# A change to a kernel

A Trainium2 kernel in Tile for eight cores. Each change is traced through the code before it is run; then its result is given, and at the end why.

## The inputs

From the reference program:

~~~python
D_MODEL = 2048
BATCH = 1
SEQ = 256
DEPTH = 1
CHUNK = 64
Q_BLOCK = 128
ROPE_THETA = 10000.0
EPS = 1e-6
DA_HEADS = 8
DA_HEAD_DIM = 128
DA_V_DIM = 2 * DA_HEAD_DIM
DA_QK_WIDTH = DA_HEADS * 2 * DA_HEAD_DIM
DA_WIDTH = DA_HEADS * DA_V_DIM
RW_HEAD_DIM = 64
RW_HEADS = D_MODEL // RW_HEAD_DIM
RW_WIDTH = RW_HEADS * RW_HEAD_DIM
RW_DECAY_RANK = max(32, int(round(math.sqrt(D_MODEL) * 1.8 / 32)) * 32)
RW_AAA_RANK = max(32, int(round(math.sqrt(D_MODEL) * 1.8 / 32)) * 32)
RW_GATE_RANK = max(32, int(round(0.6 * D_MODEL ** 0.8 / 32)) * 32)
RW_GN_EPS = 1e-5 * RW_HEAD_DIM
RW_TOTAL = 3 * RW_WIDTH + RW_DECAY_RANK + RW_AAA_RANK + RW_GATE_RANK
D_FF = -(-8 * D_MODEL // (3 * 256)) * 256
OFF_DA_Q = 0
OFF_DA_K = OFF_DA_Q + DA_QK_WIDTH
OFF_DA_V = OFF_DA_K + DA_QK_WIDTH
OFF_RW = OFF_DA_V + DA_WIDTH
OFF_GATE = OFF_RW + RW_TOTAL
N_IN = OFF_GATE + 2 * D_MODEL
kernel_name = "hybrid_diffattn_rwkv7_gated_block"
~~~

The reference program's inputs, by name, type and shape, before any split over the cores:

~~~text
x: bfloat16 [1, 256, 2048]
w_in: bfloat16 [1, 2048, 16832]
b_gate: bfloat16 [1, 4096]
g_mix_pre: bfloat16 [1, 2048]
g_mix_post: bfloat16 [1, 2048]
g_ffn_pre: bfloat16 [1, 2048]
g_ffn_post: bfloat16 [1, 2048]
da_lambda_q: bfloat16 [1, 2, 128]
da_lambda_k: bfloat16 [1, 2, 128]
da_subln_g: bfloat16 [1, 256]
rw_mu: bfloat16 [1, 6592]
rw_w0: bfloat16 [1, 2048]
rw_w_up: bfloat16 [1, 96, 2048]
rw_a0: bfloat16 [1, 2048]
rw_a_up: bfloat16 [1, 96, 2048]
rw_g_up: bfloat16 [1, 256, 2048]
rw_k_k: bfloat16 [1, 2048]
rw_k_a: bfloat16 [1, 2048]
rw_r_k: bfloat16 [1, 32, 64]
rw_ln_w: bfloat16 [1, 2048]
rw_ln_b: bfloat16 [1, 2048]
w_branch_a: bfloat16 [1, 2048, 2048]
w_branch_b: bfloat16 [1, 2048, 2048]
w_out: bfloat16 [1, 2048, 2048]
w_ffn_in: bfloat16 [1, 2048, 11264]
w_ffn_out: bfloat16 [1, 5632, 2048]
~~~

## The kernel

This version passes the check below. Parts that the changes do not touch are left out, as marked.

~~~python
import math
import numpy as np
import ml_dtypes
import concourse.bass as bass
from concourse import mybir
from contextlib import ExitStack
ACT = mybir.ActivationFunctionType
ALU = mybir.AluOpType
AX = mybir.AxisListType
BF = mybir.dt.bfloat16
F32 = mybir.dt.float32
ALL8 = ("core_a", "core_b", "hbm")
def input_shard_spec():
    c3 = (None, None, ALL8)
    c2 = (None, ALL8)
    return {
        "w_branch_a": c3, "w_branch_b": c3, "w_out": (None, ALL8, None), "w_ffn_out": c3,
        "rw_w_up": c3, "rw_a_up": c3, "rw_g_up": c3,
        "rw_w0": c2, "rw_a0": c2, "rw_k_k": c2, "rw_k_a": c2,
        "rw_r_k": (None, ALL8, None), "rw_ln_w": c2, "rw_ln_b": c2,
        "g_ffn_post": c2,
    }
# ... lines 23 to 49 left out
def kernel(tc, ins, outs):
    nc = tc.nc
    V, S, G, PE, SY = nc.vector, nc.scalar, nc.gpsimd, nc.tensor, nc.sync
    out = outs[0]
    mm = PE.matmul
    P = 128
    with tc.sbuf_pool(name="cst", bufs=1) as cp, \
# ... lines 57 to 61 left out
        def acc_tile(name):
            return pacc.tile([P, 2, 256], F32, name=name, tag="acc")
        def rw_tile(name, shape=(P, 512), dt=F32):
            return prw.tile(list(shape), dt, name=name, tag="rw")
        def at_tile(name, shape=(P, 512), dt=F32):
            return pat.tile(list(shape), dt, name=name, tag="at")
# ... lines 68 to 72 left out
        xt = p1.tile([P, 2, 2048], BF, name="xt", tag="big")
        LOW = ap.tile([P, 8, 256], BF, name="LOW", tag="LOW")
        cont = ap.tile([P, 4096], BF, name="cont", tag="cont")
# ... lines 76 to 79 left out
        OA = ap.tile([P, 2, 8, 256], BF, name="OA", tag="OA")
        NW = 8
        def wtile(name):
            return wp.tile([P, 16, 256], BF, name=name, tag="w", bufs=NW)
        data, offs = _consts()
        cst_d = nc.inline_tensor(data, name="cst_tab")
        cst = cp.tile([P, data.shape[1]], BF, name="cst")
        def C(n):
            o, w = offs[n]
            return cst[:, o:o + w]
        pra = p1.tile([16, 128], BF, name="pra")
        prm = p1.tile([P, 128], BF, name="prm")
        prm2 = p1.tile([36, 128], BF, name="prm2")
        pT2 = cp.tile([P, 36], F32, name="pT2")
        onesb = cp.tile([P, 128], BF, name="onesb")
# ... lines 95 to 100 left out
        S.dma_start(out=cst[:, 0:128], in_=cst_d[:, 0:128])
# ... lines 102 to 105 left out
        W = ins["w_in"][0].rearrange("(k p) c -> p k c", p=P)
        wlow = ap.tile([P, 16, 128], BF, name="wlow", tag="wl")
        for i in range(2):
            SY.dma_start(out=wlow[:, i * 8:i * 8 + 8, :], in_=W[:, i * 8:i * 8 + 8, bass.ds(pid * 56 + 12288, 128)])
        def load_w_dyn(name, off, pieces=2):
            t = wtile(name)
            n = 16 // pieces
            for i in range(pieces):
                SY.dma_start(out=t[:, i * n:(i + 1) * n, :],
                             in_=W[:, i * n:(i + 1) * n, bass.ds(pid * 256 + off, 256)])
            return t
        def vrow(r, apv, n):
            G.dma_start(out=prm[r:r + n, :], in_=apv.rearrange("(r c) -> r c", c=128))
        for j, o in ((48, 0), (50, 2048), (52, 4096)):
            SY.dma_start(out=prm[j:j + 2, :], in_=ins["rw_mu"][0, bass.ds(pid * 256 + o, 256)].rearrange("(r c) -> r c", c=128))
        SY.dma_start(out=prm[72:73, 0:56], in_=ins["rw_mu"][0, bass.ds(pid * 56 + 6144, 56)].rearrange("(r c) -> r c", r=1))
# ... lines 122 to 135 left out
        SY.dma_start(out=wup[0:56, 0, :], in_=wu[0:56, :])
        SY.dma_start(out=wup[0:40, 1, :], in_=wu[56:96, :])
        SY.dma_start(out=aup[40:56, 0, :], in_=au[0:16, :])
        SY.dma_start(out=aup[0:56, 1, :], in_=au[16:72, :])
        SY.dma_start(out=aup[0:24, 2, :], in_=au[72:96, :])
        SY.dma_start(out=cst[:, 128:768], in_=cst_d[:, 128:768])
        eye = C("eye")
        onesf = cp.tile([P, 128], F32, name="onesf")
        V.memset(onesf[:], 1.0)
        kcon = cp.tile([P, 4], F32, name="kcon")
# ... lines 146 to 149 left out
        mhalf = cp.tile([P, 16], F32, name="mhalf")
# ... lines 151 to 153 left out
        if True:
            sem_i = [0]
            def bcast(dst, src, pattern, acquire):
                s = cc.sems[sem_i[0]]
                sem_i[0] += 1
                inc = cc.remote_dma_broadcast_einops(dst, src, remote_sem=s, repeat=pattern)
                cc.wait_inc(s, inc, acquire=[acquire])
            man = ExitStack()
            man.enter_context(tc.manual_schedule(engines={mybir.EngineType.PE, mybir.EngineType.Activation, mybir.EngineType.DVE}))
            xg = p1.tile([P, 16, 256], BF, name="xg", tag="xg")
            gmT = cp.tile([P, 16], F32, name="gmT")
            S.preload_act_table_set("natural_log_exp_and_others")
            warm = at_tile("warm")
            def spin(n):
                for _ in range(n):
                    mm(warm[:, 0:128], onesb[:], onesb[:], start=True, stop=True)
            spin(22)
            pT = cp.tile([P, 128], F32, name="pT")
            def pv(j):
                return pT[:, j:j + 1]
            ss = cp.tile([P, 2], F32, name="ss")
            ss4 = cp.tile([P, 2, 4], F32, name="ss4")
            rstd = cp.tile([P, 2], F32, name="rstd")
            tsrc = {}
            KB = (0, 1, 2, 3)
            KO = [kb * 4 + i for kb in KB for i in range(4)]
# ... lines 180 to 182 left out
            for i, kb in enumerate(KB):
# ... lines 184 to 189 left out
                for t in range(2):
                    junk = p1.tile([P, 1024], BF, name="junk", tag="junk")
# ... lines 192 to 202 left out
            dg = cp.tile([P, 2, 128], F32, name="dg", tag="dg")
            def proj(ps, w, c0, lo=0, hi=16):
                for i in range(lo, hi):
                    k = KO[i]
                    mm(ps, w[:, k, c0:c0 + 128], xg[:, k, :], start=i == 0, stop=i == 15)
# ... lines 208 to 216 left out
            dp = cp.tile([P, 32], F32, name="dp")
# ... lines 218 to 221 left out
            rbc = cp.tile([P, 256], F32, name="rbc")
            V.tensor_copy(rbc[:], rps[:])
            def dv(j):
                return dp[:, j:j + 1]
            def shift_mix(dst, ps, mu, om, n=P, pm=None):
                pb = tp.tile([P, 258], BF, name="pb", bufs=3)
                pm = pm or tp.tile([P, 256], BF, name="pm", bufs=3)
                G.memset(pb[:, 1:2], 0.0)
                V.tensor_tensor(pb[:, 2:258], ps, rbc[:], ALU.mult)
                V.tensor_scalar(pm[:], pb[:, 1:257], mu, None, ALU.mult)
                return V.scalar_tensor_tensor(dst, pb[0:n, 2:258], om[0:n], pm[0:n, :], ALU.mult, ALU.add)
            lowx = ap.tile([64, 256], BF, name="lowx")
            shift_mix(lowx[:], lps[:], pv(72), dv(6), 64, cp.tile([P, 256], BF, name="pml", tag="gpost"))
            bcast(LOW[0:64], lowx[:], "R p f -> S p R f", LOW[:])
            gpost = cp.tile([P, 256], BF, name="gpost", tag="gpost")
# ... lines 237 to 240 left out
            lam_t = p1a.tile([P, 4, 128], BF, name="lam_t")
# ... lines 242 to 247 left out
            xow = ap.tile([32, 2048], BF, name="xow", tag="wl")
# ... lines 249 to 253 left out
            def load_w_st(name, src):
                t = wtile(name)
                sv = src.rearrange("(k p) c -> p k c", p=P)
                for i in range(2):
                    SY.dma_start(out=t[:, i * 8:(i + 1) * 8, :], in_=sv[:, i * 8:(i + 1) * 8, :])
                return t
# ... lines 260 to 266 left out
            FI = ins["w_ffn_in"][0].rearrange("(k p) c -> p k c", p=P)
# ... lines 268 to 281 left out
            rx = p1.tile([P, 2, 256], BF, name="rx")
            kx = p1.tile([P, 2, 256], BF, name="kx")
            vx = p1.tile([P, 2, 256], BF, name="vx")
            thl = p1a.tile([P, 2, 256], BF, name="thl")
            kk = p1a.tile([P, 512], BF, name="kk", tag="kk")
            sq = p1.tile([P, 512], BF, name="sq", tag="sq")
# ... lines 288 to 296 left out
            thw = p1a.tile([P, 512], F32, name="thw", tag="thw")
            tha = p1a.tile([P, 512], BF, name="tha", tag="tha")
# ... lines 299 to 318 left out
            nn = p1.tile([P, 512], F32, name="nn", tag="nn")
# ... lines 320 to 323 left out
            L = p1a.tile([P, 512], F32, name="L", tag="L")
# ... lines 325 to 327 left out
            rn = p1a.tile([P, 512], BF, name="rn", tag="rn")
            Gp = p1.tile([P, 512], BF, name="Gp", tag="Gp")
            Gm = p1.tile([P, 512], BF, name="Gm")
            Gx = p1.tile([P, 512], BF, name="Gx", tag="Gx")
            GC = cp.tile([P, 8], F32, name="GC")
# ... lines 333 to 338 left out
            pr = p1.tile([P, 1024], BF, name="pr", tag="junk")[:, 0:516].rearrange("p (a b) -> p a b", a=2)
            def evac_r(f, a):
                G.memset(pr[:, f, 1:2], 0.0)
                V.tensor_tensor(pr[:, f, 2:258], a[:, 0, :], rbc[:], ALU.mult)
            Kz = p1.tile([P, 2, 512], BF, name="Kz")
            Bz = p1.tile([P, 2, 512], BF, name="Bz")
            G.memset(Bz[:], 0.0)
            G.memset(Kz[:], 0.0)
            an = p1a.tile([P, 512], BF, name="an")
            G.tensor_scalar(an[:], tha[:], -0.5, -0.5, ALU.mult, ALU.add)
            ak = p1a.tile([P, 512], BF, name="ak")
# ... lines 350 to 357 left out
            AR = p1.tile([P, 4, 2, 128], BF, name="AR")
            def v4(t):
                return t[:].rearrange("p (a b) -> p a b", b=128)
# ... lines 361 to 372 left out
            ABK = p1.tile([P, 8, 4, 128], BF, name="ABK", tag="big")
            ABs, AKs, ABr, AKr = ([ABK[:, 2 * j + T] for T in range(2)] for j in range(4))
            Wc = p1.tile([P, 2, 4, 64], BF, name="Wc", tag="Gp")
            Uu = p1.tile([P, 2, 4, 64], BF, name="Uu", tag="Gx")
            Vz = p1.tile([P, 2, 2, 2, 128], BF, name="Vz")
            G.memset(Vz[:], 0.0)
            Khz = p1.tile([P, 2, 2, 2, 128], BF, name="Khz")
            Bhz = p1.tile([P, 2, 2, 2, 128], BF, name="Bhz")
            G.memset(Khz[:], 0.0)
            G.memset(Bhz[:], 0.0)
            Vu = p1.tile([P, 2, 2, 128], BF, name="Vu")
            Z01 = [tp.tile([P, 4, 128], BF, name=f"Z{T}") for T in range(2)]
            scale = 128 ** -0.5
            cr = p1.tile([P, 256], BF, name="cr")
            sr = p1.tile([P, 256], BF, name="sr")
            vt = p1.tile([P, 2, 256], BF, name="vt")
            ros = [p1.tile([P, 2, 256], BF, name=f"ro{i}") for i in range(2)]
            qr, kr = ros
            gate = [ap.tile([P, 2, 256], BF, name=f"gate{i}") for i in range(2)]
            late = []
            def gate_act():
                while late:
                    dst, gp = late.pop(0)
                    S.activation(gp[:], gp[:], ACT.Exp, scale=-1.0)
                    S.activation(gp[:], gp[:], ACT.Ln, bias=onesf[:, 0:1])
                    S.activation(dst, gp[:], ACT.Exp, scale=-1.0)
            def fillgen():
                for i, w in enumerate((wq, wkk)):
# ... lines 401 to 411 left out
                    rb = tp.tile([P, 2, 256], BF, name="rb", bufs=1)
                    qb = tp.tile([P, 2, 256], BF, name="qb", bufs=1)
# ... lines 414 to 427 left out
                for T in range(2):
                    ts = slice(T * 128, T * 128 + 128)
                    for i, w in enumerate((wga, wgb)):
                        for f in range(2):
# ... lines 432 to 436 left out
                            gp = p1.tile([P, 128], F32, name=f"gp{T}{i}{f}", tag=f"gp{i}{f}")
# ... lines 438 to 442 left out
            done = [0]
            def fill(n):
                for _ in range(n):
                    if next(fg, 0) == 0:
                        break
                    done[0] += 1
            def fill_to(n):
                fill(n - done[0])
            def amat(dst, Xz, T, part, mask):
                ps = rw_tile("amps", (P, 4, 128))
                for f in range(2):
                    for p in range(2):
                        o = f * 256 + T * 128
                        mm(ps[:, f * 2 + p, :], Xz[:, p, o:o + 128], AR[:, f * 2 + T, part, :], start=True, stop=True)
                V.tensor_tensor(dst, ps[:], mask, ALU.mult)
            def chunk_solve(T):
# ... lines 459 to 464 left out
                XX = tp.tile([P, 4, 128], BF, name=f"XX{T}")
# ... lines 466 to 469 left out
                Z = Z01[T]
                yield
                XT = ABs[T]
                def av():
                    ps = rw_tile("avps", (P, 4, 64))
                    for f in range(2):
                        for p in range(2):
                            mm(ps[:, f * 2 + p, :], AKs[T][:, f * 2 + p, :], Vu[:, T, f, p * 64:p * 64 + 64], start=True, stop=True)
                    S.copy(Z[:, :, 64:128], ps[:])
# ... lines 479 to 481 left out
                def sqx(X, XT, lev):
                    nxt = nx = None
                    if lev < 5:
# ... lines 485 to 487 left out
                        nxt = tp.tile([P, 4, 128], BF, name=f"XT{T}")
                        S.copy(nxt[:], xtp[:])
                        if lev < 4:
# ... lines 491 to 493 left out
                            nx = tp.tile([P, 4, 128], BF, name=f"XX{T}")
                            S.copy(nx[:], xp[:])
                    return nxt, nx
                def addz(XT, Z, lev):
                    zps = rw_tile("zps", (P, 4, 128))
                    for h in range(4):
                        mm(zps[:, h, :], XT[:, h, :], Z[:, h, :], start=True, stop=True)
                    if lev < 5:
                        zn = tp.tile([P, 4, 128], BF, name=f"Z{T}")
                        V.tensor_tensor(zn[:], zps[:], Z[:], ALU.add)
                        return zn
                    V.tensor_tensor(Wc[:, T], zps[:, :, 0:64], Z[:, :, 0:64], ALU.add)
                    V.tensor_tensor(Uu[:, T], zps[:, :, 64:128], Z[:, :, 64:128], ALU.add)
                lev0 = 0
                if T == 0:
# ... lines 509 to 516 left out
                    Z = addz(XT, Z, 0)
                    yield
                    Z = addz(XT1, Z, 1)
                    yield
                    XT, XX = XT2, XX2_
                    lev0 = 2
                for lev in range(lev0, 6):
                    nxt, nx = sqx(XX, XT, lev)
                    Z = addz(XT, Z, lev)
                    XT, XX = nxt, nx
                    yield
            def rparts(T):
                for dst, Xz in ((AKr[T], Kz), (ABr[T], Bz)):
                    amat(dst, Xz, T, 1, mask_ui)
            xoT = cp.tile([P, 2, 16, 16], BF, name="xoT")
            xog = cp.tile([P, 2, 16, 16], BF, name="xog", tag="rbx")
            gpp = cp.tile([P, 16], F32, name="gpp")
            ll = cp.tile([P, 2, 128], F32, name="ll", tag="dg")
            l2 = cp.tile([P, 2], F32, name="l2")
            lam = cp.tile([P, 1], F32, name="lam")
            oaT = ap.tile([P, 2, 2, 128], BF, name="oaT")
# ... lines 538 to 556 left out
            def softmax(t):
# ... lines 558 to 562 left out
                nb = tp.tile([P, 2], F32, name="nb")
                V.tensor_reduce(nb[:], sps[:, :, 0:nk], AX.X, ALU.max, negate=True)
                V.tensor_scalar(nb[:], nb[:], scale, None, ALU.mult)
                pe = tp.tile([P, 2, 256], F32, name="pe", bufs=1)
                sm = tp.tile([P, 2], F32, name="sm")
# ... lines 568 to 572 left out
                pd = tp.tile([P, 256], BF, name="pd")
# ... lines 574 to 577 left out
                pdT = tp.tile([P, 2, 128], BF, name="pdT")
# ... lines 579 to 585 left out
                so = tp.tile([P, 1], F32, name="so")
                rs = tp.tile([P, 1], F32, name="rs")
                oj = tp.tile([P, 256], BF, name="oj", bufs=1)
# ... lines 589 to 591 left out
                on = tp.tile([P, 256], BF, name="on", bufs=1)
# ... lines 593 to 601 left out
            Gh = p1.tile([P, 512], BF, name="Gh")
            Kh = p1.tile([P, 512], BF, name="Kh", tag="Kh")
            Bh = p1.tile([P, 512], BF, name="Bh", tag="Bh")
            gT = p1.tile([P, 512], BF, name="gT")
            rkr = p1.tile([P, 512], BF, name="rkr")
            DG = p1.tile([P, 3, 2, 128], BF, name="DG")
            Gmm = p1.tile([P, 3, 2, 128], BF, name="Gmm")
            M1 = p1.tile([P, 3, 2, 128], BF, name="M1")
            def hats():
                V.tensor_tensor(Gh[:].rearrange("p (c t) -> p c t", t=64), Gm[:].rearrange("p (c t) -> p c t", t=64),
                                GC[:].unsqueeze(2).broadcast_to([P, 8, 64]), ALU.mult)
                V.tensor_tensor(Bh[:], kb_[:], Gh[:], ALU.mult)
                V.tensor_tensor(Kh[:], kp[:], Gh[:], ALU.mult)
            def hatz(src, dst):
                tps = rw_tile("tps", (P, 4, 128), BF)
                for T in range(2):
                    for f in range(2):
                        o = f * 256 + T * 128
                        PE.transpose(tps[:, T * 2 + f, :], src[:, o:o + 128], eye)
                for q in range(2):
                    sl = slice(64 * q, 64 * q + 64)
                    S.copy(dst[sl, q].rearrange("p a b c -> p (a b) c"), tps[sl])
            def lowgate():
                zg = at_tile("zg", (P, 2, 256))
                for f in range(2):
                    for s in range(5):
                        mm(zg[:, f, :], gup[:, s, f * 128:(f + 1) * 128], sgl[:, s, :], start=s == 0, stop=s == 4)
                S.copy(gT[:], zg[:].rearrange("p a b -> p (a b)"))
            def bonus():
                bv = p1a.tile([P, 512], BF, name="bv", tag="kk")
                bps = at_tile("bps")
                mm(bps[:], C("bd"), rkr[:], start=True, stop=True)
                V.tensor_tensor(bv[:], bps[:], vx[:].rearrange("p a b -> p (a b)"), ALU.mult)
                for f in range(2):
                    sl = slice(f * 256, f * 256 + 256)
                    V.scalar_tensor_tensor(bv[:, sl], bv[:, sl], pv(66 + f), gT[:, sl], ALU.add, ALU.mult)
                for f in range(2):
                    sl = slice(f * 256, f * 256 + 256)
                    V.tensor_scalar(gT[:, sl], gT[:, sl], pv(64 + f), None, ALU.mult)
                return bv
            ARv = AR[:].rearrange("p (f t) a b -> p t f a b", f=2)
            ST = [None, Gmm[:, 0]]
            def chunk_state(c):
                T, q = c // 2, c % 2
                ps = rw_tile("gps", (P, 2, 128))
                for f in range(2):
                    mm(ps[:, f, :], Khz[:, q, T, f, :], Vu[:, T, f, :], start=True, stop=False)
                    mm(ps[:, f, :], Bhz[:, q, T, f, :], Uu[:, T, 2 * f:2 * f + 2, :].rearrange("p a b -> p (a b)"), start=False, stop=True)
                V.tensor_tensor(Gmm[:, c], ps[:], mask_bd, ALU.mult)
                if c:
                    ps = rw_tile("mps", (P, 2, 128))
                    for f in range(2):
                        mm(ps[:, f, :], Wc[:, T, 2 * f:2 * f + 2, :].rearrange("p a b -> p (a b)"), Bhz[:, q, T, f, :], start=True, stop=False)
                        mm(ps[:, f, :], eye, DG[:, c, f, :], start=False, stop=True)
                    V.tensor_tensor(M1[:, c], ps[:], mask_bd, ALU.mult)
            def chain(c):
                ps = rw_tile("sps", (P, 2, 128))
                for f in range(2):
                    mm(ps[:, f, :], eye, Gmm[:, c, f, :], start=True, stop=False)
                    mm(ps[:, f, :], M1[:, c, f, :], ST[c][:, f, :], start=False, stop=True)
                sn = p1.tile([P, 2, 128], BF, name=f"S{c + 1}")
                V.tensor_copy(sn[:], ps[:])
                ST.append(sn[:])
            def pad(T):
                for dz, du in ((Wz2, Wc), (Uz2, Uu)):
                    dzf = dz[:, T].rearrange("p (f c) i -> p f (c i)", f=2)
                    duf = du[:, T].rearrange("p (f c) i -> p f c i", f=2)
                    S.copy(dzf[:, :, 0:64], duf[:, :, 0, :])
                    S.copy(dzf[:, :, 192:256], duf[:, :, 1, :])
            def rhat(T):
                ps = rw_tile("rhps", (P, 2, 128))
                for f in range(2):
                    for p in range(2):
                        mm(ps[:, f, :], Wz2[:, T, 2 * f + p, :], ABr[T][:, 2 * f + p, :], start=p == 0, stop=p == 1)
                V.tensor_tensor(Rh[:, T], ps[:], ARv[:, T, :, 1, :], ALU.add)
            vlt = p1.tile([P, 2, 2, 128], F32, name="vlt", tag="nn")
            ysqt = p1.tile([P, 2, 2, 128], BF, name="ysqt", tag="sq")
            def y_out(T):
# ... lines 680 to 699 left out
                rg = p1.tile([P, 2, 128], BF, name=f"rg{T}")
                S.activation(rg[:], vl, ACT.Exp, scale=-0.5)
                V.tensor_tensor(rg[:], rg[:], glv[:, T], ALU.mult)
                ob = ap.tile([P, 2, 128], BF, name=f"ob{T}")
# ... lines 704 to 707 left out
            mA = ap.tile([P, 2, 2, 128], BF, name="mA")
            m2 = ap.tile([P, 2, 2, 128], BF, name="m2")
            def branch_a(T, f):
                ts = slice(T * 128, T * 128 + 128)
                a = rw_tile(f"bra{T}{f}", (P, 2, 256))
                for k in range(16):
                    mm(a[:, 0, 0:128], wba[:, k, f * 128:f * 128 + 128], OA[:, T, k // 2, (k % 2) * 128:(k % 2) * 128 + 128], start=k == 0, stop=k == 15)
                V.tensor_tensor(mA[:, T, f, :], gate[0][:, f, ts], a[:, 0, 0:128], ALU.mult)
            def branch_b(T, only=None):
                ts = slice(T * 128, T * 128 + 128)
                for f in (range(2) if only is None else (only,)):
                    a = rw_tile(f"brb{T}{f}", (P, 2, 256))
                    for k in range(16):
                        mm(a[:, 0, 0:128], wbb[:, k, f * 128:f * 128 + 128], OB[:, T, k // 2, (k % 2) * 128:(k % 2) * 128 + 128], start=k == 0, stop=k == 15)
                    mB = tp.tile([P, 128], F32, name="mB", bufs=1)
                    V.tensor_tensor(mB[:], gate[1][:, f, ts], a[:, 0, 0:128], ALU.mult)
                    V.tensor_tensor(m2[:, T, f, :], mA[:, T, f, :], mB[:], ALU.add)
            def mix(T, SRC):
                for j in range(4):
                    a = acc_tile(f"mix{T}{j}") if j % 2 == 1 else rw_tile(f"mix{T}{j}", (P, 2, 256))
                    av = a[:].rearrange("p a b -> p (a b)").rearrange("p (f t) -> p f t", t=128)
                    for f in range(4):
                        ft = j * 4 + f
                        for k in range(2):
                            mm(av[:, f, :], wo[:, k, ft * 128:(ft + 1) * 128], m2[:, T, k, :], start=k == 0, stop=k == 1)
                    dst = SRC[:, :, 4 * j:4 * j + 4, :].rearrange("p s f t -> p f s t")
                    src = av.rearrange("p f (s t) -> p f s t", t=16)
                    if j % 2 == 1:
                        V.tensor_copy(dst, src)
                    else:
                        S.copy(dst, src)
                sm_ = cc.sems[sem_i[0]]
                sem_i[0] += 1
                inc = cc.remote_dma_broadcast_einops(RX[T][:], SRC.rearrange("p s f t -> p s (f t)"),
                                                     remote_sem=sm_, rearrange="R p S f -> S p R f")
                cc.wait_inc(sm_, inc, acquire=[RX[T][:]])
            def rs16(st, name, T):
                ln = cp.tile([P, 16], F32, name=name + "l", tag="rsl")
                r_ = cp.tile([P, 16], F32, name=name)
                S.activation(ln[:], st[:], ACT.Ln, scale=1.0 / 2048, bias=kcon[:, 1:2])
                S.activation(r_[:], ln[:], ACT.Exp, scale=-0.5)
                return r_
            x1s = [None, None]
            def norm(T):
                mg, sq1, hg, sq2 = nbuf(T)
                ms = rw_tile(f"ms{T}", (P, 16, 16))
                for r in range(8):
                    mm(ms[:].rearrange("p a b -> p (a b)"), eye, RX[T][:, r, :], start=r == 0, stop=r == 7)
                S.activation(sq1, ms[:], ACT.Square)
                V.tensor_tensor(sq2, ms[:], gpp[:].unsqueeze(2).broadcast_to([P, 16, 16]), ALU.mult)
                V.tensor_tensor(mg, ms[:], pT2[:, 0:16].unsqueeze(2).broadcast_to([P, 16, 16]), ALU.mult)
                yield
                st1 = at_tile(f"st1{T}", (P, 16))
                for f in range(16):
                    mm(st1[:], onesb[:], sq1[:, f, :], start=f == 0, stop=f == 15)
                r1 = rs16(st1, f"r1{T}", T)
                x1 = ap.tile([P, 16, 16], BF, name=f"x1{T}")
                r1x = r1[:].unsqueeze(1).broadcast_to([P, 16, 16])
                V.tensor_tensor(hg, sq2, r1x, ALU.mult)
                V.tensor_tensor(hg, hg, xog[:, T], ALU.add)
                bcast(H2[:, T], hg.rearrange("p a b -> p (a b)"), "R p f -> S p R f", H2[:, T])
                V.tensor_tensor(mg, mg, r1x, ALU.mult)
                V.tensor_tensor(x1[:], mg, xoT[:, T], ALU.add)
                S.activation(sq2, x1[:], ACT.Square)
                x1s[T] = x1
                yield
                st2 = at_tile(f"st2{T}", (P, 16))
                for f in range(16):
                    mm(st2[:], onesb[:], sq2[:, f, :], start=f == 0, stop=f == 15)
                r2o = rs16(st2, f"r2o{T}", T)
                bcast(R2[:, T], r2o[:], "R p f -> S p R f", R2[:, T])
                yield
            def vmix():
                for T in range(2):
                    S.copy(Z01[T][:, :, 0:64], tps[:, 2 * T:2 * T + 2, :].rearrange("p a (b c) -> p (a b) c", b=2))
                vps = at_tile("vps", (P, 4, 128))
                for T in range(2):
                    for f in range(2):
                        mm(vps[:, T * 2 + f, :], vx[:, f, T * 128:(T + 1) * 128], C("cen"), start=True, stop=True)
                S.copy(Vu[:].rearrange("p a b c -> p (a b) c"), vps[:])
# ... lines 788 to 790 left out
            for T in range(2):
                for f in range(2):
                    PE.transpose(tps[:, T * 2 + f, :], AR[:, f * 2 + T, 0, :], eye)
            g0, g1 = chunk_solve(0), chunk_solve(1)
            next(g0)
            next(g0)
# ... lines 797 to 806 left out
            vx_ = shift_mix(vx[:, 1, :], a21[:, 0, :], pv(53), dv(5))
            man.close()
            man.enter_context(tc.manual_schedule(engines={mybir.EngineType.PE, mybir.EngineType.Activation}))
            Vzf = Vz[:].rearrange("p a b c d -> p (a b) (c d)")
            Vuf = Vu[:].rearrange("p a b c -> p (a b) c")
            fill(12)
            next(g0)
            G.tensor_copy(Vzf[:, :, 0:64], Vuf[:, :, 0:64])
            G.tensor_copy(Vzf[:, :, 192:256], Vuf[:, :, 64:128])
            Uz2 = p1a.tile([P, 2, 4, 128], BF, name="Uz2", tag="L")
            Wz2 = p1a.tile([P, 2, 4, 128], BF, name="Wz2", tag="thw")
            G.memset(Uz2[:], 0.0)
            G.memset(Wz2[:], 0.0)
            for c in (1, 2):
                for f in range(2):
                    G.tensor_scalar(DG[:, c, f, :], eye, GC[:, f * 4 + c:f * 4 + c + 1], None, ALU.mult)
            fill(6)
            next(g0)
            with tc.issue_after((vx_).ins):
                for f in range(2):
                    pm = tp.tile([P, 256], BF, name="pm", bufs=3)
                    V.tensor_scalar(pm[:], pr[:, f, 1:257], pv(48 + f), None, ALU.mult)
                    V.scalar_tensor_tensor(rx[:, f, :], pr[:, f, 2:258], dv(f), pm[:], ALU.mult, ALU.add)
                V.tensor_scalar(sgl[:], sgl[:], 0.5, 0.5, ALU.mult, ALU.add)
                hats()
                V.tensor_tensor(AR[:, :, 1, :], rx[:].rearrange("p f (t b) -> p (f t) b", b=128), v4(Gp), ALU.mult)
            next(g1)
            next(g0)
            fill(6)
            next(g0)
            next(g1)
            lowgate()
            next(g0)
            rparts(0)
            next(g1)
            fill(6)
            next(g0)
            hatz(Kh, Khz)
            hatz(Bh, Bhz)
            lam_own()
            Rh = p1.tile([P, 2, 2, 128], BF, name="Rh", tag="Kh")
            colA.close()
            OB = ap.tile([P, 2, 8, 256], BF, name="OB", tag="cont")
            H2 = ap.tile([P, 2, 8, 256], BF, name="H2")
            R2 = ap.tile([P, 2, 8, 16], F32, name="R2")
            RX = [ap.tile([P, 8, 256], BF, name="RX0", tag="LOW"), ap.tile([P, 8, 256], BF, name="RX1", tag="wl")]
            x1d = [nc.dram_tensor(f"x1_all{T}", [128, 2048], BF) for T in range(2)]
            colO = ExitStack()
            cc = colO.enter_context(tc.collective(replica_groups=[list(range(8))], shared_outs=[
                OA[:], OB[:], RX[0][:], RX[1][:], H2[:], R2[:]], sems=10))
            sem_i[0] = 0
            pad(0)
            s0, s1 = softmax(0), softmax(1)
            fill(8)
            next(g1)
            rhat(0)
            chunk_state(0)
# ... lines 864 to 867 left out
            prv = bv[:].rearrange("p (f t b) -> p t f b", f=2, b=128)
            y0, y1 = y_out(0), y_out(1)
            fill(8)
            next(y0)
            next(g1)
            fill(8)
            next(y0)
            fill(6)
            next(g1)
            next(s0)
            fill(8)
            chunk_state(1)
            next(s0)
            next(g1)
            fill(8)
            next(s0)
            next(s1)
            fill(10)
            chain(1)
            next(s1)
            next(s0)
            next(g1)
            fill(16)
            rparts(1)
            next(s1)
            next(s0)
            fill(16)
            next(s1)
            pad(1)
            fill(16)
            next(s1)
            gate_act()
            fill_to(160)
            rhat(1)
            chunk_state(2)
            gate_act()
            chain(2)
            branch_a(0, 0)
            next(y1)
            branch_a(0, 1)
            next(y1)
            branch_b(0)
            SRC0 = p1.tile([P, 16, 256], BF, name="SRC0", tag="big")
            def nbuf(T):
                if T == 0:
                    return [SRC0[:, 8 + i, :].rearrange("p (a b) -> p a b", a=16) for i in range(4)]
                return [p2.tile([P, 16, 16], BF, name=f"nb{i}")[:] for i in range(4)]
            fill(10)
            mix(0, SRC0[:, 0:8, :].rearrange("p s (f t) -> p s f t", t=16))
            n0, n1 = norm(0), norm(1)
            fill_to(192)
            gate_act()
            fill_to(212)
            gate_act()
            next(n0)
            fill(100)
            next(n0)
            gate_act()
            branch_a(1, 0)
            branch_a(1, 1)
            ph1.close()
            p2 = ph2.enter_context(tc.sbuf_pool(name="ph2", bufs=1, reuse_waits="tile"))
            tp = ph2.enter_context(tc.sbuf_pool(name="tp2", bufs=2, reuse_waits="tile"))
            SRC1 = p2.tile([P, 8, 16, 16], BF, name="SRC1")
            F1 = [p2.tile([P, 8, 4, 128], BF, name=f"F1{T}") for T in range(2)]
            F2 = [p2.tile([P, 8, 128], BF, name=f"F2{T}") for T in range(2)]
            F3 = [p2.tile([P, 9, 128], BF, name=f"F3{T}") for T in range(2)]
            Y = [p2.tile([P, 8, 258], BF, name=f"Y{t}") for t in range(2)]
            shared = [F1[0][:], F1[1][:], F2[0][:], F2[1][:], F3[0][:], F3[1][:], Y[0][:], Y[1][:], x1d[0][:, :], x1d[1][:, :]]
            w45 = []
            for gu_ in range(2):
                t = wtile(f"w45{gu_}")
                for h in range(2):
                    SY.dma_start(out=t[:, h * 8:h * 8 + 8, :],
                                 in_=FI[:, h * 8:h * 8 + 8, bass.ds(pid * 704 + 5632 * gu_ + 448, 256)])
                w45.append(t)
            w5 = p2.tile([P, 16, 2, 64], BF, name="w5")
            FO = ins["w_ffn_out"][0].rearrange("(r c) n -> r c n", c=704)
            wfo = []
            for i, t0 in enumerate((0, 2)):
                t = wtile(f"wfo{i}")
                for r in range(8):
                    SY.dma_start(out=t[:, 2 * r:2 * r + 2, :],
                                 in_=FO[r, t0 * 128:(t0 + 2) * 128, :].rearrange("(t p) n -> p t n", p=P))
                wfo.append(t)
            t = wtile("wfo2")
            SY.dma_start(out=t[:, 0:8, :], in_=FO[:, 512:640, :].rearrange("r p n -> p r n"))
            FOh = FO[:, 640:704, :].rearrange("(i two) p n -> two p i n", two=2)
            for two in range(2):
                SY.dma_start(out=t[two * 64:two * 64 + 64, 8:12, :], in_=FOh[two])
            wfo.append(t)
            X1 = p2.tile([P, 2, 2048], BF, name="X1")
            def x1_out(T):
                x1t = p2.tile([16, 2048], BF, name=f"x1t{T}")
                for h in range(2):
                    xps = at_tile(f"x1ps{T}{h}", (16, 8, 128), BF)
                    for f in range(8):
                        PE.transpose(xps[:, f, :], x1s[T][:, h * 8 + f, :], eye)
                    V.tensor_copy(x1t[:, h * 1024:(h + 1) * 1024], xps[:].rearrange("p a b -> p (a b)"))
                bcast(x1d[T][:, :], x1t[:], "R p f -> S (R p) f", x1d[T][:, :])
                SY.dma_start(out=X1[:, T, :], in_=x1d[T][:, :])
            def dstage():
                colO.close()
                c_ = ph2.enter_context(tc.collective(replica_groups=[list(range(8))], shared_outs=shared, sems=10))
                sem_i[0] = 0
                return c_
            def glu(dst, gps, ups, r2g, r2u, n, shape):
                g = tp.tile([P, 256], F32, name="gg")
                sg = tp.tile([P, 256], BF, name="gs")
                u = tp.tile([P, 256], BF, name="uu")
                def v(t):
                    w = t[0:n, 0:shape * 128]
                    return w if shape == 1 else w.rearrange("p (a b) -> p a b", b=128)
                V.tensor_tensor(v(g), gps, r2g, ALU.mult)
                ls = S.activation(v(sg), v(g), ACT.Silu)
                V.tensor_tensor(v(u), ups, r2u, ALU.mult)
                V.tensor_tensor(dst, v(sg), v(u), ALU.mult)
                return ls
            def lg(i, gu_, k):
                if i < 4:
                    return wfi[i // 2][gu_][:, k, (i % 2) * 128:(i % 2) * 128 + 128]
                return w45[gu_][:, k, 64:192]
            def v16(ps):
                return ps.rearrange("p (a b) -> p a b", b=16)
            fo = [[p2.tile([P, 4, 128], BF, name=f"fo0{T}"), p2.tile([P, 128], BF, name=f"fo1{T}"), p2.tile([64, 128], BF, name=f"fo2{T}")] for T in range(2)]
            h2s = [H2[:, T].rearrange("p r (f t) -> p r f t", t=16) for T in range(2)]
            r2s = [R2[:, T].rearrange("p a b -> p (a b)") for T in range(2)]
            def ff_in(T, b):
                h2 = h2s[T]
                r2x = r2s[T].unsqueeze(1).broadcast_to([P, 2, 128])
                a = rw_tile(f"ff{T}{b}", (P, 2, 256))
                av = a[:].rearrange("p j (i t) -> p j i t", t=128)
                for i in range(2):
                    for j in range(2):
                        for k in range(16):
                            mm(v16(av[:, j, i, :]), lg(2 * b + i, j, k), h2[:, :, k, :], start=k == 0, stop=k == 15)
                    yield
                glu(fo[T][0][:, 2 * b:2 * b + 2, :], av[:, 0], av[:, 1], r2x, r2x, P, 2)
                yield
            def ff_z(T):
                h2, r2 = h2s[T], r2s[T]
                a = rw_tile(f"ffz{T}", (P, 2, 256))
                for j in range(2):
                    for k in range(16):
                        mm(v16(a[:, j, 0:128]), lg(4, j, k), h2[:, :, k, :], start=k == 0, stop=k == 15)
                for k in range(16):
                    mm(v16(a[:, 0, 128:256]), w5[:, k].rearrange("p a b -> p (a b)"), h2[:, :, k, :], start=k == 0, stop=k == 15)
                glu(fo[T][1][:], a[:, 0, 0:128], a[:, 1, 0:128], r2, r2, P, 1)
                return glu(fo[T][2][:], a[0:64, 0, 128:256], a[64:128, 0, 128:256], r2[0:64], r2[64:128], 64, 1)
            def f_ag1(T):
                bcast(F1[T][:].rearrange("p r t f -> p r (t f)"), fo[T][0][:].rearrange("p t f -> p (t f)"), "R p f -> S p R f", F1[T][:])
            def f_ag2(T):
                bcast(F2[T][:], fo[T][1][:], "R p f -> S p R f", F2[T][:])
                sm_ = cc.sems[sem_i[0]]
                sem_i[0] += 1
                inc = cc.remote_dma_broadcast_einops(F3[T][0:64, 1:9, :], fo[T][2][:], remote_sem=sm_, repeat="R p f -> S p R f")
                inc += cc.remote_dma_broadcast_einops(F3[T][64:128, 0:8, :], fo[T][2][:], remote_sem=sm_, repeat="R p f -> S p R f")
                cc.wait_inc(sm_, inc, acquire=[F3[T][:]])
            branch_b(1, 0)
            branch_b(1, 1)
            mix(1, SRC1[:])
            next(n0)
            def run(T, b, mid=None, late=None):
                g = ff_in(T, b)
                next(g)
                if mid:
                    next(mid)
                next(g)
                if late:
                    next(late)
                next(g)
            man.close()
            man.enter_context(tc.manual_schedule(engines={mybir.EngineType.PE, mybir.EngineType.Activation, mybir.EngineType.DVE}))
            ga, gb = ff_in(0, 0), ff_in(0, 1)
            next(ga)
            next(ga)
            next(n1)
            next(gb)
            next(n1)
            next(gb)
            next(n1)
            pre18 = S.preload_act_table_set("silu_and_others")
            for gu_ in range(2):
                S.copy(w5[:, :, gu_, :], w45[gu_][:, :, 192:256])
            next(ga)
            next(gb)
            cc = dstage()
            f_ag1(0)
# ... lines 1056 to 1063 left out
            f_ag2(1)
            man.close()
            man.enter_context(tc.manual_schedule(engines={mybir.EngineType.PE, mybir.EngineType.Activation,
                                                          mybir.EngineType.DVE, mybir.EngineType.Pool}))
            def ffn_out(t):
                steps = []
                for r in range(8):
                    for i in range(4):
                        steps.append((F1[t][:, r, i, :], wfo[i // 2][:, 2 * r + i % 2, :]))
                for r in range(8):
                    steps.append((F2[t][:, r, :], wfo[2][:, r, :]))
                for i in range(4):
                    steps.append((F3[t][:, 2 * i + 1, :], wfo[2][:, 8 + i, :]))
                n = len(steps)
                yg = p2.tile([P, 258], BF, name=f"yg{t}")
                yj = tp.tile([P, 256], BF, name="yj")
                ysum = tp.tile([P, 2], F32, name="ysum")
                nh = 1 + t
                w = 256 // nh
                for h in range(nh):
                    cs = slice(h * w, h * w + w)
                    yp = (acc_tile(f"yo{t}")[:, 0, 0:w] if h == 0 else rw_tile(f"yo{t}{h}")[:, 0:w])
                    for i, (f_, w_) in enumerate(steps):
                        mm(yp, f_, w_[:, cs], start=i == 0, stop=i == n - 1)
                    S.activation(yj[:, cs], yp, ACT.Square, accum_out=ysum[:, h:h + 1])
                    V.tensor_tensor(yg[:, cs], yp, gpost[:, cs], ALU.mult)
                if nh == 2:
                    V.tensor_tensor(ysum[:, 0:1], ysum[:, 0:1], ysum[:, 1:2], ALU.add)
                V.tensor_copy(yg[:, 256:257], ysum[:, 0:1])
                V.tensor_tensor(yg[:, 257:258], ysum[:, 0:1], yg[:, 256:257], ALU.subtract)
                sm_ = cc.sems[sem_i[0]]
                sem_i[0] += 1
                inc = cc.remote_dma_broadcast_einops(Y[t][:], yg[:], remote_sem=sm_, repeat="R p f -> S p R f")
                if t == 1:
                    G.dma_start(out=out[0, 0:128, :], in_=ot0[0][:].rearrange("p a b -> p (a b)"))
                cc.wait_inc(sm_, inc, acquire=[Y[t][:]])
            ot0 = []
            def final(t):
                sst = tp.tile([P, 1], F32, name="sst")
                V.tensor_reduce(sst[:], Y[t][:, :, 256:258], AX.XY, ALU.add)
                rr_ = tp.tile([P, 1], F32, name="rr_")
                S.activation(rr_[:], sst[:], ACT.Ln, scale=1.0 / 2048, bias=kcon[:, 1:2])
                S.activation(rr_[:], rr_[:], ACT.Exp, scale=-0.5)
                ot = p2.tile([P, 8, 256], BF, name=f"ot{t}")
                X1v = X1[:, t].rearrange("p (r c) -> p r c", r=8)
                for q in range(2, 4):
                    qs = slice(q * 2, q * 2 + 2)
                    S.activation(ot[:, qs], Y[t][:, qs, 0:256], ACT.Copy, scale=rr_[:])
                for q in range(4):
                    qs = slice(q * 2, q * 2 + 2)
                    if q < 2:
                        V.tensor_scalar(ot[:, qs], Y[t][:, qs, 0:256], rr_[:], None, ALU.mult)
                    V.tensor_tensor(ot[:, qs], ot[:, qs], X1v[:, qs], ALU.add)
                    if t:
                        (S if q == 1 else SY).dma_start(out=out[0, 128:256, q * 512:(q + 1) * 512], in_=ot[:, qs].rearrange("p a b -> p (a b)"))
                ot0.append(ot)
            with tc.issue_after((ls).ins):
# ... lines 1121 to 1124 left out
            final(1)
            man.close()
            ph2.close()
~~~

## The check

Each version is built for the chip and then run in the instruction-level simulator with its race detector on. The run must end, and the outputs must be finite and agree with the reference within bounds. A version can fail by a data race, a semaphore race, a deadlock, NaN or inf, wrong values, a read of memory that it has not written, or a refusal by the build. The simulator fills memory that was never written with NaN and refuses most reads of bytes that still belong to an earlier tile. Tile gives a tile its slot at its first write; tiles of one tag take their slots in the order in which the code first writes them, while other ready work may be reordered; a deadlock over slots is found when the kernel is built.

## Change 1, to the kernel above

~~~diff
--- before.py
+++ after.py
@@ -881,32 +881,35 @@
             next(g1)
             fill(8)
             next(s0)
+            fill(8)
+            next(s0)
             next(s1)
-            fill(10)
+            fill(6)
             chain(1)
             next(s1)
+            next(g1)
+            fill(12)
             next(s0)
-            next(g1)
-            fill(16)
             rparts(1)
+            fill(8)
             next(s1)
-            next(s0)
-            fill(16)
+            fill(14)
             next(s1)
             pad(1)
-            fill(16)
-            next(s1)
-            gate_act()
-            fill_to(160)
+            fill(10)
             rhat(1)
             chunk_state(2)
+            fill(8)
+            next(s1)
+            fill_to(160)
             gate_act()
+            branch_a(0, 0)
             chain(2)
-            branch_a(0, 0)
-            next(y1)
             branch_a(0, 1)
             next(y1)
-            branch_b(0)
+            branch_b(0, 0)
+            next(y1)
+            branch_b(0, 1)
             SRC0 = p1.tile([P, 16, 256], BF, name="SRC0", tag="big")
             def nbuf(T):
                 if T == 0:
@@ -917,13 +920,13 @@
             n0, n1 = norm(0), norm(1)
             fill_to(192)
             gate_act()
-            fill_to(212)
+            fill_to(208)
             gate_act()
+            fill_to(224)
             next(n0)
-            fill(100)
+            branch_a(1, 0)
             next(n0)
             gate_act()
-            branch_a(1, 0)
             branch_a(1, 1)
             ph1.close()
             p2 = ph2.enter_context(tc.sbuf_pool(name="ph2", bufs=1, reuse_waits="tile"))
@@ -936,20 +939,20 @@
             shared = [F1[0][:], F1[1][:], F2[0][:], F2[1][:], F3[0][:], F3[1][:], Y[0][:], Y[1][:], x1d[0][:, :], x1d[1][:, :]]
             w45 = []
             for gu_ in range(2):
-                t = wtile(f"w45{gu_}")
+                w45.append(wtile(f"w45{gu_}"))
+            for gu_ in (1, 0):
                 for h in range(2):
-                    SY.dma_start(out=t[:, h * 8:h * 8 + 8, :],
+                    SY.dma_start(out=w45[gu_][:, h * 8:h * 8 + 8, :],
                                  in_=FI[:, h * 8:h * 8 + 8, bass.ds(pid * 704 + 5632 * gu_ + 448, 256)])
-                w45.append(t)
             w5 = p2.tile([P, 16, 2, 64], BF, name="w5")
             FO = ins["w_ffn_out"][0].rearrange("(r c) n -> r c n", c=704)
             wfo = []
-            for i, t0 in enumerate((0, 2)):
-                t = wtile(f"wfo{i}")
+            for i in range(2):
+                wfo.append(wtile(f"wfo{i}"))
+            for i in (1, 0):
                 for r in range(8):
-                    SY.dma_start(out=t[:, 2 * r:2 * r + 2, :],
-                                 in_=FO[r, t0 * 128:(t0 + 2) * 128, :].rearrange("(t p) n -> p t n", p=P))
-                wfo.append(t)
+                    SY.dma_start(out=wfo[i][:, 2 * r:2 * r + 2, :],
+                                 in_=FO[r, 2 * i * 128:(2 * i + 2) * 128, :].rearrange("(t p) n -> p t n", p=P))
             t = wtile("wfo2")
             SY.dma_start(out=t[:, 0:8, :], in_=FO[:, 512:640, :].rearrange("r p n -> p r n"))
             FOh = FO[:, 640:704, :].rearrange("(i two) p n -> two p i n", two=2)
@@ -1023,8 +1026,12 @@
                 inc = cc.remote_dma_broadcast_einops(F3[T][0:64, 1:9, :], fo[T][2][:], remote_sem=sm_, repeat="R p f -> S p R f")
                 inc += cc.remote_dma_broadcast_einops(F3[T][64:128, 0:8, :], fo[T][2][:], remote_sem=sm_, repeat="R p f -> S p R f")
                 cc.wait_inc(sm_, inc, acquire=[F3[T][:]])
+            man.close()
+            man.enter_context(tc.manual_schedule(engines={mybir.EngineType.PE, mybir.EngineType.Activation, mybir.EngineType.DVE}))
+            ga, gb = ff_in(0, 0), ff_in(0, 1)
             branch_b(1, 0)
             branch_b(1, 1)
+            next(ga)
             mix(1, SRC1[:])
             next(n0)
             def run(T, b, mid=None, late=None):
@@ -1036,10 +1043,6 @@
                 if late:
                     next(late)
                 next(g)
-            man.close()
-            man.enter_context(tc.manual_schedule(engines={mybir.EngineType.PE, mybir.EngineType.Activation, mybir.EngineType.DVE}))
-            ga, gb = ff_in(0, 0), ff_in(0, 1)
-            next(ga)
             next(ga)
             next(n1)
             next(gb)
@@ -1076,6 +1079,7 @@
                     steps.append((F3[t][:, 2 * i + 1, :], wfo[2][:, 8 + i, :]))
                 n = len(steps)
                 yg = p2.tile([P, 258], BF, name=f"yg{t}")
+                ysf = yg[:, 256:258].bitcast(F32)
                 yj = tp.tile([P, 256], BF, name="yj")
                 ysum = tp.tile([P, 2], F32, name="ysum")
                 nh = 1 + t
@@ -1085,12 +1089,11 @@
                     yp = (acc_tile(f"yo{t}")[:, 0, 0:w] if h == 0 else rw_tile(f"yo{t}{h}")[:, 0:w])
                     for i, (f_, w_) in enumerate(steps):
                         mm(yp, f_, w_[:, cs], start=i == 0, stop=i == n - 1)
-                    S.activation(yj[:, cs], yp, ACT.Square, accum_out=ysum[:, h:h + 1])
+                    S.activation(yj[:, cs], yp, ACT.Square, accum_out=(ysum[:, h:h + 1] if nh == 2 else ysf))
                     V.tensor_tensor(yg[:, cs], yp, gpost[:, cs], ALU.mult)
                 if nh == 2:
-                    V.tensor_tensor(ysum[:, 0:1], ysum[:, 0:1], ysum[:, 1:2], ALU.add)
-                V.tensor_copy(yg[:, 256:257], ysum[:, 0:1])
-                V.tensor_tensor(yg[:, 257:258], ysum[:, 0:1], yg[:, 256:257], ALU.subtract)
+                    V.tensor_tensor(ysf, ysum[:, 0:1], ysum[:, 1:2], ALU.add)
+                    final_add(0)
                 sm_ = cc.sems[sem_i[0]]
                 sem_i[0] += 1
                 inc = cc.remote_dma_broadcast_einops(Y[t][:], yg[:], remote_sem=sm_, repeat="R p f -> S p R f")
@@ -1098,10 +1101,12 @@
                     G.dma_start(out=out[0, 0:128, :], in_=ot0[0][:].rearrange("p a b -> p (a b)"))
                 cc.wait_inc(sm_, inc, acquire=[Y[t][:]])
             ot0 = []
+            rr1 = [None]
             def final(t):
                 sst = tp.tile([P, 1], F32, name="sst")
-                V.tensor_reduce(sst[:], Y[t][:, :, 256:258], AX.XY, ALU.add)
+                V.tensor_reduce(sst[:], Y[t][:, :, 256:258].bitcast(F32), AX.XY, ALU.add)
                 rr_ = tp.tile([P, 1], F32, name="rr_")
+                rr1[0] = rr_
                 S.activation(rr_[:], sst[:], ACT.Ln, scale=1.0 / 2048, bias=kcon[:, 1:2])
                 S.activation(rr_[:], rr_[:], ACT.Exp, scale=-0.5)
                 ot = p2.tile([P, 8, 256], BF, name=f"ot{t}")
@@ -1109,14 +1114,27 @@
                 for q in range(2, 4):
                     qs = slice(q * 2, q * 2 + 2)
                     S.activation(ot[:, qs], Y[t][:, qs, 0:256], ACT.Copy, scale=rr_[:])
-                for q in range(4):
-                    qs = slice(q * 2, q * 2 + 2)
-                    if q < 2:
+                ot0.append(ot)
+                if t:
+                    for q in range(4):
+                        final_add(1, q)
+                else:
+                    for q in range(2):
+                        qs = slice(q * 2, q * 2 + 2)
                         V.tensor_scalar(ot[:, qs], Y[t][:, qs, 0:256], rr_[:], None, ALU.mult)
-                    V.tensor_tensor(ot[:, qs], ot[:, qs], X1v[:, qs], ALU.add)
-                    if t:
-                        (S if q == 1 else SY).dma_start(out=out[0, 128:256, q * 512:(q + 1) * 512], in_=ot[:, qs].rearrange("p a b -> p (a b)"))
-                ot0.append(ot)
+            def final_add(t, q=None):
+                ot = ot0[t]
+                X1v = X1[:, t].rearrange("p (r c) -> p r c", r=8)
+                if t == 0:
+                    for q in range(2):
+                        qs = slice(q * 4, q * 4 + 4)
+                        V.tensor_tensor(ot[:, qs], ot[:, qs], X1v[:, qs], ALU.add)
+                    return
+                qs = slice(q * 2, q * 2 + 2)
+                if q < 2:
+                    V.tensor_scalar(ot[:, qs], Y[t][:, qs, 0:256], rr1[0][:], None, ALU.mult)
+                V.tensor_tensor(ot[:, qs], ot[:, qs], X1v[:, qs], ALU.add)
+                (S if q == 1 else SY).dma_start(out=out[0, 128:256, q * 512:(q + 1) * 512], in_=ot[:, qs].rearrange("p a b -> p (a b)"))
             with tc.issue_after((ls).ins):
                 S.preload_act_table_set("natural_log_exp_and_others")
             ffn_out(0)
~~~

### Trace

1. Hunks in order, no judgement.
 - a: reorders `fill`, `next(s0)`, `next(s1)`, `next(g1)`, `rhat(1)`, `chunk_state(2)`, `branch_a(0, ·)`, `next(y1)`; splits `branch_b(0)`; drops one `gate_act()`. Touches PSUM tags rw, acc, at, and tags `gp{i}{f}`.
 - b: `fill_to(212)` becomes 208, then 224; `fill(100)` goes; `branch_a(1, 0)` moves between two `next(n0)`.
 - c: w45 and wfo loads run index 1 before 0 (tag "w", 8 slots).
 - d: the schedule change and the first `next(ga)` move ahead of `mix(1, …)`.
 - e: the square sum goes into `yg[:, 256:258]` as one fp32 instead of a bf16 pair.
 - f: `final` is split; `final_add(0)` runs inside `ffn_out(1)`.

2. Are generators stepped the same number of times in hunk a? Old s0 in the replaced span: two steps; new: one after the added `fill(8)`, one after `fill(12)`, two. s1: old five, new five (before `chain(1)`, after it, after `fill(8)`, after `fill(14)`, after the second `fill(8)`). g1: one and one. y1: two and two. No step is lost. `pad(1)`, which reads Wc and Uu of T=1, still follows the g1 step; `rhat(1)` follows `pad(1)` and `rparts(1)`; `chain(2)` follows `chunk_state(2)`. Producers stay ahead of consumers.

3. Does dropping a `gate_act()` let a T=1 gp tile need a slot whose T=0 reader comes later? Tag `gp{i}{f}` is shared across T; if p1 keeps one slot, a T=1 write must follow the three activations on the T=0 tile. The printed fills before the hunk sum to 12+6+6+6+8+8+8+6+8+8 = 76. New fills: 8+6+12+8+14+10+8 = 66, giving 142, then `fill_to(160)`; the old sum was 76+10+16+16+16 = 134. Whether lines 797-806 and 864-867 hold more fills is not printed. Gates are 2·2·2 groups; at 16 matmuls each that is 64 per T, so 160 and 224 would be the two ends. With that reading the first T=1 gp is written near 176, after the `gate_act()` at 160. The loop `while late:` drains everything queued, so one call does what two did.

4. Does `branch_a(0, 0)` read `gate[0][:, f, ts]` before it is written? Its multiply now follows `fill_to(160)` and `gate_act()`, as before. The old order also had `branch_b(0)` read gate[1] of T=0 with no fill beyond 160, so all four T=0 groups are queued by then.

5. Does 224 reach the end where `fill(100)` did? The old call exhausted the generator. T=1 has the same four groups as T=0. If each contributes 16 counts, ends fall at 176, 192, 208, 224, matching the new stops exactly. A tail after the last yield would leave `gate[1][:, 1, 128:256]` unwritten for `branch_b(1, 1)`. But the T=0 tail must run by count 160 for `branch_b(0)`, and the loop body is the same, so the T=1 tail lands by 224 if a half is 64. The yields themselves are in `fillgen`, partly left out; this stays a small residue. `branch_a(1, 0)` needs only gate[0] of T=1, two groups finished by 192 and drained there.

6. Can moving `branch_b(0, 0)` before the second `next(y1)` make cores wait on each other? It reads `OB[:, 0, …]`, filled by y0, whose steps come well before on every core; it needs nothing of y1. It takes one rw tile, which its own multiply frees; the old order had `branch_a(0, 1)` at that place with one rw tile too. mA for f=0 and f=1 is written before `branch_b(0, 0)` and `branch_b(0, 1)` read it. The broadcast order s1, y1, mix stays, so the sems are numbered alike. `branch_a(1, 0)` between norm steps reads `OA[:, 1]`, sent by s1 earlier; no send sits behind it that a peer's s1 needs.

7. Does the reversed load order trap a slot? Both `wtile` calls only name tiles; slots go at the first write, now w45[1], w45[0], wfo[1], wfo[0], wfo2. The same five slots are demanded in the same sequence, from the same released weights. Contents: `FO[r, 2 * i * 128:(2 * i + 2) * 128, :]` gives 0:256 for i=0 and 256:512 for i=1, the old t0 = 0, 2. `w45[gu_]` keeps offset `5632 * gu_ + 448`. Names match data.

8. Does the earlier `next(ga)` read something not there, or starve rw? It multiplies `wfi[0][j]` by `h2s[0]`, that is `H2[:, 0]`, sent and awaited in the second `next(n0)`, already issued. R2 is read only by `glu` in the third step, after the R2 broadcast. The weights: wfi loads are written in lines 268-281 ahead of w45 in the SY order, so they do not wait behind w45. Do they need a slot held until `mix(1)`? Late in the kernel wba, wbb, wo and four wfi tiles make seven at most against `NW = 8`; no need for wo's slot.
 PSUM: ff00 ([P,2,256] fp32 = 2 KiB, one bank) is now held across mix(1), whose j=0 and j=2 take rw, each freed by its `S.copy`. The old code already held ff00 while n1 took ms1 and while gb took ff01, so rw has at least two slots. With two: ff00 in one, mix j=0, then j=2, then ms1, then ff01 in the other, each after the former's reader. That runs.
 DVE now follows code order from `branch_b(1, 0)`: brb multiplies, then mix copies. PE reaches ga only after the brb matmuls, and no DVE instruction ahead waits on ga's third step. No cycle.

9. Is the fp32 view legal? Columns 256:258 of bf16 start at byte 512 and hold 4 bytes: one aligned fp32 in SBUF. The Trainium skill's SBUF page requires an operand to start at a multiple of its element size; 512 meets 4. In Y, rows are 516 bytes = 129 words, so `Y[t][:, :, 256:258].bitcast(F32)` is [P, 8, 1] with step 129, starting at word 128 of each row. Aligned, and eight sums reduce over XY in fp32.
 Who writes it? For t=0, `accum_out=ysf` with one pass of 256 columns. For t=1, halves go to ysum[:, 0:1] and ysum[:, 1:2], then V adds into ysf. Both precede the broadcast of `yg[:]`. The columns 0:256 are written by V, disjoint.
 Could the bits be changed? The broadcast is bf16 to bf16, a byte move. The low half may read as a bf16 NaN pattern, but nothing computes on it as bf16: every arithmetic read of Y uses 0:256 or the fp32 view. A checker that inspected DMA payloads as bf16 would object; the check names NaN on the way, so a little risk remains. Values are the sums themselves, more exact than the hi/lo pair.

10. Does `final_add(0)` find its tile? Line 1123-1124 are left out, but the old `ffn_out(1)` read `ot0[0]` in its output DMA, so `final(0)` runs before it. `final(0)` appends ot and writes q=2,3 by S and q=0,1 by V. `final_add(0)` adds 0:4 and 4:8, covering all eight; the DMA is traced afterwards, so Tile orders it. For t=1, `ot0.append(ot)` precedes `final_add(1, q)`, and `rr1[0]` is then final(1)'s rr_. q=0,1 scale then add; q=2,3 add onto the S copies; four output DMAs cover 0:2048. `X1[:, t]` is loaded as before.

11. Weighing. No certain fault appears. The open points are the unseen yield count behind 224 and the fp32 bits carried in a bf16 broadcast. The riskiest new access is `Y[t][:, :, 256:258].bitcast(F32)`, closed by `accum_out=(… else ysf)` and `V.tensor_tensor(ysf, …)` with 4-byte alignment. The forecast is that the version passes.

Verdict before the run: it passes the check (chance of passing: 85 in 100).

### Result

The version produced NaN or inf.

~~~text
concourse.bass_interp.WorkerFailure: Worker process crashed during simulation: 3 (exit code 1), 5 (exit code 1)
Worker 3 raised bass_rust.NonfiniteError: yg0_2435 has 1 nan elements, 0.0030281007751937986%
(The other workers' errors are in this exception's `raised`, and on stderr.)
~~~

## Trying a fix

Step 9 named it: the low half of the fp32 written through `ysf` can be a bf16 NaN. Worker 3's 1 nan is 1 of 128·258 = 33024 elements of `yg0`, 0.003028%. A finite bf16 high/low pair cures both `t`; `final_add` stays.

~~~diff
--- before.py
+++ after.py
@@ -1080,5 +1080,4 @@
                 n = len(steps)
                 yg = p2.tile([P, 258], BF, name=f"yg{t}")
-                ysf = yg[:, 256:258].bitcast(F32)
                 yj = tp.tile([P, 256], BF, name="yj")
                 ysum = tp.tile([P, 2], F32, name="ysum")
@@ -1090,8 +1089,11 @@
                     for i, (f_, w_) in enumerate(steps):
                         mm(yp, f_, w_[:, cs], start=i == 0, stop=i == n - 1)
-                    S.activation(yj[:, cs], yp, ACT.Square, accum_out=(ysum[:, h:h + 1] if nh == 2 else ysf))
+                    S.activation(yj[:, cs], yp, ACT.Square, accum_out=ysum[:, h:h + 1])
                     V.tensor_tensor(yg[:, cs], yp, gpost[:, cs], ALU.mult)
                 if nh == 2:
-                    V.tensor_tensor(ysf, ysum[:, 0:1], ysum[:, 1:2], ALU.add)
+                    V.tensor_tensor(ysum[:, 0:1], ysum[:, 0:1], ysum[:, 1:2], ALU.add)
+                V.tensor_copy(yg[:, 256:257], ysum[:, 0:1])
+                V.tensor_tensor(yg[:, 257:258], ysum[:, 0:1], yg[:, 256:257], ALU.subtract)
+                if nh == 2:
                     final_add(0)
                 sm_ = cc.sems[sem_i[0]]
@@ -1105,5 +1107,5 @@
             def final(t):
                 sst = tp.tile([P, 1], F32, name="sst")
-                V.tensor_reduce(sst[:], Y[t][:, :, 256:258].bitcast(F32), AX.XY, ALU.add)
+                V.tensor_reduce(sst[:], Y[t][:, :, 256:258], AX.XY, ALU.add)
                 rr_ = tp.tile([P, 1], F32, name="rr_")
                 rr1[0] = rr_
~~~

Columns 256 and 257 now each hold a rounded finite number, and the reduction adds both, as in the version that passed. The pair is written before `final_add(0)`, so the broadcast has its sources. No tile or semaphore is added. What remains is a fault that the early stop hid in `final_add` or in the tail of `ffn_out(1)`; the traced order there looks sound. Chance of passing: 91 in 100.

The patched version passed the check.

The run confirms that the square sum's fp32 bits in a bf16 tile were the fault; the patched version was not run on a chip. The patch cures it: columns 256 and 257 hold real bf16 values again. It gives up the change's fp32 sum, with two more Vector instructions per tile, and keeps the split `final_add` and the rest. No other printed place has the slip.

## Why change 1 failed

The deciding rule is the check's own: a version fails by NaN or inf, and each read of `yg` is judged in the dtype of the view it is read through, which for the broadcast's `yg[:]`, taken without a bitcast, is bf16. Before the change a rounded sum and its remainder were stored, both real bf16 values. The access that tripped is not named; likely it is the broadcast of `yg[:]`. On a chip the same-dtype DMA moves bytes and all arithmetic uses the right views, so only the checker objects.

The trace in hindsight. Step 9 reached the cause and then priced it as "a little risk remains" because "nothing computes on it as bf16". It gave little weight to a checker reading DMA payloads as bf16, though the check's text lists NaN or inf as a failure of its own and the broadcast carries the tile as BF.

The chance was also never counted. A low half is a NaN pattern when its eight exponent bits are all ones and its mantissa is nonzero, about 1 in 256 for roughly uniform bits. One sum per partition makes 128 per core and tile, and 128 × 8 × 2 = 2048 low halves in all, so roughly eight such patterns are expected. With such a check, failure was close to certain.

Step 11 closed the access by naming the two writers of `ysf` and 4-byte alignment. Neither says anything about the bit patterns. The step counts and fill sums of steps 2 and 3 recount correctly; the 16 matmuls per gate group there are a supposition, not a printed count. Step 5's "matching the new stops exactly" holds only for 192, 208 and 224, since no `fill_to` stops at 176; the failure does not turn on it.

To carry over. When a change bitcasts fp32 values into a bf16 tile, check every access that handles those bytes under the bf16 dtype, copies and broadcasts included, and multiply the 1-in-256 chance of a NaN-like low half by the number of values stored.
